# One layer: gated mixer branches, top-4 expert routing, embedding gate, final norm

A Trainium2 kernel in raw Bass, and a series of changes to it. Each change is traced through the code, then its result is given.

The kernel runs one layer over 256 tokens, held as two tiles of 128 partitions, with one hand-written program per engine and semaphores for every order between them. Weight halves arrive in a ring of `NB = 4` slots; for each half before `SPLIT` the scalar engine copies the high part, GpSimd subtracts to get the low part, and the tensor engine works from both; the `pg` halves are used whole. The mixer's results pass through eight PSUM banks guarded by `filled` and `drained`, and the residual is summed in `x`, which is loaded again (`x_reloaded`) before the mixer's output is added. The expert loop makes 32 passes of 64 slots, plus overflow passes, accumulating in four `ACC` banks. The tail adds those banks to `x`, normalises, transposes into `hT`, forms a sigmoid gate for `yproj`, adds the product to `x` and applies the final norm.

## The inputs

The reference program's inputs, by name, type and shape:

~~~text
x: float32 [1, 256, 1024]
p: float32 [1, 1, 256, 256]
mix_norm: float32 [1, 1024]
w_in: float32 [1, 1024, 7184]
sgu_ln_g: float32 [1, 1024]
sgu_ln_b: float32 [1, 1024]
sgu_w: float32 [1, 8, 128, 128]
sgu_b: float32 [1, 8, 128]
conv_w: float32 [1, 4, 2048]
conv_b: float32 [1, 2048]
dt_bias: float32 [1, 16]
a_log: float32 [1, 16]
d_skip: float32 [1, 16]
ssm_norm: float32 [1, 1024]
w_branch_a: float32 [1, 1024, 1024]
w_branch_b: float32 [1, 1024, 1024]
w_out: float32 [1, 1024, 1024]
ffn_norm: float32 [1, 1024]
w_router: float32 [1, 1024, 32]
b_router: float32 [1, 32]
w1: float32 [1, 32, 1024, 2048]
b1: float32 [1, 32, 2048]
w2: float32 [1, 32, 1024, 1024]
b2: float32 [1, 32, 1024]
ple_norm: float32 [1, 1024]
w_ple_gate: float32 [1, 1024, 1024]
w_ple_proj: float32 [1, 256, 1024]
final_norm: float32 [1024]
~~~

## The kernel

This version passes the check below. Parts that the changes do not touch are left out, as marked.

~~~python
from contextlib import ExitStack
import concourse.bass as bass
from concourse import mybir
FP32 = mybir.dt.float32
FP32R = mybir.dt.float32r
I32 = mybir.dt.int32
ALU = mybir.AluOpType
ACT = mybir.ActivationFunctionType
AX = mybir.AxisListType
P = 128
D = 1024
TOKENS = 256
TT = TOKENS // P
KT = D // P
W = 512
HALVES = D // W
CHUNK = 64
SGU_HEADS = 8
HEADS = 16
HEAD_DIM = 64
GROUPS = 4
HPG = HEADS // GROUPS
GDIM = D // GROUPS
CONV_TILES = 16
TAPS = 4
B0, C0 = 8, 12
PLE = 256
E = 32
TOPK = 4
F = 1024
LIMIT = 7.0
ALPHA = 1.702
RMS_EPS = 1e-6
LN_EPS = 1e-5
BIG = 3.0e38
OFF_U, OFF_V, OFF_Z, OFF_XBC = 0, D, 2 * D, 3 * D
OFF_DT = OFF_XBC + CONV_TILES * P
OFF_GA = OFF_DT + HEADS
OFF_GB = OFF_GA + D
SLOTS = 64
OVF = TOKENS * TOPK // SLOTS
W1C, W2C = KT, KT // 2
NCH = W1C + W2C
HALF = KT * TOKENS
NATURAL = ("v", "u", "z", "ga", "gb", "wa", "wb", "wo", "pg")
WEIGHTS = [("xbc", b, j) for b in range(4) for j in range(2)]
WEIGHTS += [(n, b, kh) for n in NATURAL for b in range(2) for kh in range(2)]
HALF_OF = {name: i for i, name in enumerate(WEIGHTS)}
NB = 4
FIRST_WA = HALF_OF["wa", 0, 0]
SPLIT = HALF_OF["pg", 0, 0]
# ... lines 52 to 77 left out
UNITS = unit_order()
UNIT = {name: i for i, name in enumerate(UNITS)}
BANKS = 8
ROWS = {"mix": 0, "ffn": 8, "ple": 16, "ssm": 24, "sgu_b": 32, "conv_b": 40, "conv_w": 56}
NROWS = 56 + TAPS * CONV_TILES
def build(nc, x_in, p_in, mix_norm, w_in, sgu_ln_g, sgu_ln_b, sgu_w, sgu_b, conv_w, conv_b, dt_bias,
# ... lines 84 to 86 left out
    with ctx:
        def sb(name, shape, dt=FP32):
            return ctx.enter_context(nc.sbuf_tensor(name, shape, dt))
        def sem(name):
            return ctx.enter_context(nc.semaphore(name))
        def alias(name, at, shape, dt=FP32R):
            with ExitStack() as inner:
                if at:
                    inner.enter_context(nc.sbuf_tensor(f"below_{name}", [P, at // 4], FP32))
                return inner.enter_context(nc.sbuf_tensor(name, shape, dt))
        X_AT, HT_AT = 0, TT * D * 4
        BLK_AT = HT_AT + KT * TOKENS * 4
        RING_AT = BLK_AT + NB * HALF * 4
        CHUNK_BYTES = 2 * F * 4
# ... lines 101 to 118 left out
        gb = sb("gb", [P, TT, D])
        ident = sb("ident", [P, P])
        upper = sb("upper", [P, P])
        strict = sb("strict", [P, P])
# ... lines 123 to 131 left out
        ssq = sb("ssq", [P, TT])
        rstd = sb("rstd", [P, TT])
        vstat = sb("vstat", [P, TT, 2, 6])
        vmean = sb("vmean", [P, TT, 2])
# ... lines 136 to 143 left out
        def chunk(i, a=0, n=2 * F):
            return wring[:, i, a:a + n]
# ... lines 146 to 157 left out
        def flat(t):
            return t[:, :, :].rearrange("p a b -> p (a b)")
# ... lines 160 to 168 left out
        b1_all = flat(gb)[0:E, :]
        xn = ga
        g_sb, sig_sb, lin_sb, act_sb = (xc[:, i * W:(i + 1) * W] for i in range(4))
        actT = xc[:, 2048:2560]
# ... lines 173 to 179 left out
        NJ = E + OVF + 1
        def table(at, n, rows=P):
            return hc[0:rows, at:at + n]
# ... lines 183 to 201 left out
        banks = [ctx.enter_context(nc.psum_tensor(f"bank{i}", [P, W], FP32)) for i in range(BANKS)]
        ACC = [[banks[t * 2 + dh] for dh in range(2)] for t in range(TT)]
        GLU, LIN, YB, TB = banks[4:8]
# ... lines 205 to 225 left out
        ms_done = sem("ms_done")
        rstd_done = sem("rstd_done")
        xn_done = sem("xn_done")
        tap_done = sem("tap_done")
        conv_done = sem("conv_done")
# ... lines 231 to 279 left out
        acc_done = sem("acc_done")
        x2_done = sem("x2_done")
        x3_done = sem("x3_done")
        tail_filled = sem("tail_filled")
        tail_hT = sem("tail_hT")
        tail_gate = sem("tail_gate")
        tail_sig = sem("tail_sig")
        out_ready = sem("out_ready")
        stored = sem("stored")
        def bank_of(name):
            return banks[UNIT[name] % BANKS]
        def wait_filled(eng, name):
            i = UNIT[name]
            eng.wait_ge(filled[i % BANKS], i // BANKS + 1)
        def wait_empty(eng, name):
            i = UNIT[name]
            if i >= BANKS:
                eng.wait_ge(drained[i % BANKS], i // BANKS)
        def wait_taken(eng, *names):
            for name in names:
                i = UNIT[name]
                eng.wait_ge(drained[i % BANKS], i // BANKS + 1)
        def all_of(kind):
            return [n for n in UNITS if n[0] == kind]
        def full(name):
            return filled[UNIT[name] % BANKS]
        def empty(name):
            return drained[UNIT[name] % BANKS]
        def weights_used(eng, i):
            kind, b, part = WEIGHTS[i]
            if kind == "xbc":
                wait_filled(eng, (kind, b, part))
            elif part == 0:
                eng.wait_ge(row_half_used, 2 * NATURAL.index(kind) + b + 1)
            else:
                wait_filled(eng, (kind, b, 1))
        def high(i):
            return (blk_hi1 if i < FIRST_WA else blk_hi2)[:, i % NB, :]
        def seg4(ap):
            return ap.rearrange("p (a b) -> p a b", b=P)
        def bcast(ap, shape):
            return ap.to_broadcast(shape)
        block = ctx.enter_context(nc.Block())
        @block.sync
        def _(sp):
# ... lines 325 to 337 left out
            def load(dst, src, done):
                sp.dma_start(dst, src).then_inc(done, 16)
# ... lines 340 to 360 left out
            def chunk_src(e, c):
                if c < W1C:
                    return w1[0, e, c * P:(c + 1) * P, :]
                r = (c - W1C) * 2 * P
                return w2[0, e, r:r + 2 * P, :].rearrange("(k p) n -> p k n", p=P)
            def chunk_dst(c):
                if c < W1C:
                    return wring[:, c, :]
                return wring[:, c, :].rearrange("p (k n) -> p k n", k=2)
            def load_chunk(c):
                sp.dma_start(chunk_dst(c), chunk_src(0, c)).then_inc(loaded[c], 16)
# ... lines 372 to 412 left out
            for t in range(TT):
                sp.wait_ge(out_ready, t + 1)
                sp.dma_start(out[0, t * P:(t + 1) * P, :], xn[:, t, :]).then_inc(stored, 16)
            sp.wait_ge(stored, 16 * TT)
        @block.gpsimd
        def _(pool):
            nc.gpsimd.memset(ident[:], 0.0)
            nc.gpsimd.memset(upper[:], 1.0)
            nc.gpsimd.memset(strict[:], 1.0)
            nc.gpsimd.memset(ones[:], 1.0)
            nc.gpsimd.iota(slot_id[:].rearrange("p (a s) -> p a s", a=2), pattern=[[0, 2], [1, SLOTS]], base=0,
                           channel_multiplier=0, allow_small_or_imprecise_dtypes=True)
            nc.gpsimd.iota(row_id[:], pattern=[[0, 1]], base=0, channel_multiplier=1,
                           allow_small_or_imprecise_dtypes=True).then_inc(pool_step, 1)
            pool.wait_ge(pool_step, 1)
            nc.gpsimd.affine_select(out=ident[:], in_=ident[:], compare_op=ALU.not_equal, fill=1.0, base=0,
                                    pattern=[[-1, P]], channel_multiplier=1)
            nc.gpsimd.affine_select(out=upper[:], in_=upper[:], compare_op=ALU.is_ge, fill=0.0, base=0,
                                    pattern=[[1, P]], channel_multiplier=-1)
            nc.gpsimd.affine_select(out=strict[:], in_=strict[:], compare_op=ALU.is_ge, fill=0.0, base=-1,
                                    pattern=[[1, P]], channel_multiplier=-1).then_inc(consts, 1)
            def subtract(dst, raw, hi, done):
                nc.gpsimd.tensor_tensor(dst, raw, hi.bitcast(FP32), ALU.subtract).then_inc(done, 1)
            for i in range(SPLIT):
                if i == HALF_OF["xbc", 3, 0]:
                    pool.wait_ge(wdt_high, 1)
                    subtract(wdt_lo[:], wdt.rearrange("p k h -> p (k h)"), wdt_hi[:], wdt_low)
                pool.wait_ge(blk_high, i + 1)
                subtract(blk_lo[:, i % NB, :], blk[:, i % NB, :], high(i), blk_low)
        @block.tensor
        def _(pe):
            mm = nc.tensor.matmul
            def transposes(name, parts):
                wait_empty(pe, name)
                bank = bank_of(name)
                for i, part in enumerate(parts):
                    k, m = part.shape
                    last = nc.tensor.transpose(bank[0:m, i * P:i * P + k], part, ident[0:k, 0:k])
                last.then_inc(full(name), 1)
            def dense(name, lhsT, rhs):
                wait_empty(pe, name)
                n = len(lhsT)
                for k in range(n):
                    last = mm(bank_of(name)[:, :], lhsT[k], rhs[k], start=(k == 0), stop=(k == n - 1))
                last.then_inc(full(name), 1)
            def three(out, lhs, rhs, start, stop):
                mm(out, lhs[1], rhs[0], start=start, stop=False)
                mm(out, lhs[0], rhs[0], start=False, stop=False)
                return mm(out, lhs[0], rhs[1], start=False, stop=stop)
# ... lines 462 to 482 left out
            for t in range(TT):
                pe.wait_ge(xn_done, t + 1)
                for h in range(2):
                    transposes(("xT", t, h), [v[:, t, (4 * h + i) * P:(4 * h + i + 1) * P] for i in range(4)])
# ... lines 487 to 563 left out
            def y_diag(c, hf):
                name = ("yd", c, hf)
                pe.wait_ge(decay_done, c * GROUPS + 2 * hf + 2)
                wait_empty(pe, name)
                for i in range(8):
                    h = 8 * hf + i
                    last = mm(bank_of(name)[:, i * HEAD_DIM:(i + 1) * HEAD_DIM], decay[c][:, h, :],
                              xdt[:, c, h * HEAD_DIM:(h + 1) * HEAD_DIM], start=True, stop=True)
                last.then_inc(full(name), 1)
            def y_off(hf):
                name = ("yo", hf)
                wait_taken(pe, ("state", hf))
                wait_empty(pe, name)
                for i in range(2):
                    g = 2 * hf + i
                    last = mm(bank_of(name)[:, i * GDIM:(i + 1) * GDIM], xbcT[:, C0 + g, P:2 * P],
                              state[:, g * GDIM:(g + 1) * GDIM], start=True, stop=True)
                last.then_inc(full(name), 1)
# ... lines 582 to 606 left out
            def embed(b):
                for t in range(TT):
                    dense(("pp", b, t), [pT[:, k, t * P:(t + 1) * P] for k in range(2)],
                          [wpp[:, k, b * W:(b + 1) * W] for k in range(2)])
# ... lines 611 to 618 left out
            for t in range(TT):
                pe.wait_ge(xn_done, TT + t + 1)
                for h in range(2):
                    transposes(("fT", t, h), [xn[:, t, (4 * h + i) * P:(4 * h + i + 1) * P] for i in range(4)])
            wait_taken(pe, *all_of("fT"))
            name = ("logit",)
# ... lines 625 to 641 left out
            def gather(wait):
                wait()
                for k in range(KT):
                    for t in range(TT):
                        last = mm(YB[:, k * SLOTS:(k + 1) * SLOTS], xn[:, t, k * P:(k + 1) * P], sel[:, t, :],
                                  start=(t == 0), stop=(t == TT - 1))
                last.then_inc(gathered, 1)
            def scatter(wait):
                wait()
                for t in range(TT):
                    for dh in range(2):
                        last = mm(ACC[t][dh][:, :], selgT[dh * SLOTS:(dh + 1) * SLOTS, t, :],
                                  y_sb[dh * SLOTS:(dh + 1) * SLOTS, :], start=False, stop=True, skip_group_check=True)
                return last
            def expert(j, more):
                pe.wait_ge(xg_done, j + (1 + more))
                for c in range(W1C):
                    pe.wait_ge(loaded[c], 16 * j + 16)
                    for bank, off in ((GLU, 0), (LIN, F)):
                        for dh in range(2):
                            last = mm(bank[dh * SLOTS:(dh + 1) * SLOTS, :], xgT[:, c, :],
                                      wring[:, c, off + dh * W:off + (dh + 1) * W], start=(c == 0), stop=False)
                    last.then_inc(chunk_used, 1)
                pe.wait_ge(aux_done, j + 1)
                for bank, off in ((GLU, 0), (LIN, F)):
                    for dh in range(2):
                        last = mm(bank[dh * SLOTS:(dh + 1) * SLOTS, :], esel, b1_all[:, off + dh * W:off + (dh + 1) * W],
                                  start=False, stop=True)
                last.then_inc(hid_filled, 1)
                def copied_out():
                    pe.wait_ge(y_copied, j + 1)
                    pe.wait_ge(selT_done, j + 1)
                scatter(copied_out)
                gather(lambda: pe.wait_ge(sel_done, j + (2 + more)))
                pe.wait_ge(actv_done, j + 1)
                for i in range(4):
                    last = nc.tensor.transpose(TB[:, i * P:(i + 1) * P], act_sb[:, i * P:(i + 1) * P], ident[:])
                last.then_inc(actT_filled, 1)
                pe.wait_ge(xg_done, j + (2 + more))
                pe.wait_ge(actT_done, j + 1)
                for c in range(W2C):
                    pe.wait_ge(loaded[W1C + c], 16 * j + 16)
                    for kk in range(2):
                        f = 2 * c + kk
                        for dh in range(2):
                            a = (f % 4) * P + (f // 4) * SLOTS
                            last = mm(YB[dh * SLOTS:(dh + 1) * SLOTS, :], actT[:, a:a + SLOTS],
                                      wring[:, W1C + c, kk * D + dh * W:kk * D + (dh + 1) * W],
                                      start=(f == 0), stop=(f == KT - 1))
                    last.then_inc(chunk_used, 1)
                for t in range(TT):
                    last = nc.tensor.transpose(TB[:, t * P:(t + 1) * P], selg[:, t, :], ident[:])
                last.then_inc(selT_filled, 1)
            pe.wait_ge(gate_done, 1)
            for t in range(TT):
                last = nc.tensor.transpose(TB[0:E, t * P:(t + 1) * P], gj[:, t, 0:E], ident[:])
            last.then_inc(gateT_filled, 1)
            pe.wait_ge(late_loaded, 16 * 3)
            gather(lambda: pe.wait_ge(sel_done, 1))
            pe.wait_ge(gateT_done, 1)
            for t in range(TT):
                for dh in range(2):
                    mm(ACC[t][dh][:, :], gateT[:, t * P:(t + 1) * P], b2_all[:, dh * W:(dh + 1) * W], start=True, stop=True)
            with pe.Fori(0, E) as j:
                expert(j, 0)
            pe.wait_ge(extra_done, 1)
            n = pe.value_load(n_extra[0:1, 0:1], min_val=0, max_val=OVF - 1)
            with pe.If(n > 0):
                pe.wait_ge(selT_done, E + 1)
                for t in range(TT):
                    last = mm(TB[0:E, 0:1], mask[:, t, :], ones[:, 0:1], start=(t == 0), stop=(t == TT - 1))
                last.then_inc(ovf_mm, 1)
                pe.wait_ge(ovf_dve, 1)
                mm(TB[0:E, 1:2], upper[0:E, 0:E], ecnt[:, 1:2], start=True, stop=True).then_inc(ovf_mm, 1)
                for t in range(TT):
                    last = nc.tensor.transpose(TB[0:E, P + t * P:P + (t + 1) * P], rj[:, t, 0:E], ident[:])
                last.then_inc(ovf_mm, 1)
                pe.wait_ge(ovf_dve, 3)
                for t in range(TT):
                    mm(TB[:, 384 + t * OVF:384 + (t + 1) * OVF], rankT[:, t * P:(t + 1) * P], onehot[:, E:E + OVF],
                       start=True, stop=True)
                    mm(TB[:, 416 + t * OVF:416 + (t + 1) * OVF], gateT[:, t * P:(t + 1) * P], onehot[:, E:E + OVF],
                       start=True, stop=True)
                mm(TB[0:1, 448:448 + OVF], row_id[:], onehot[:, E:E + OVF], start=True, stop=True).then_inc(ovf_mm, 1)
                pe.wait_ge(ovf_dve, 5)
                pe.wait_ge(y_copied, E + 1)
                gather(lambda: pe.wait_ge(sel_done, E + 2))
                with pe.Fori(0, n) as q:
                    expert(q + E, 1)
            pe.wait_ge(y_copied, n + (E + 1))
            pe.wait_ge(selT_done, n + (E + 1))
            scatter(lambda: None).then_inc(acc_done, 1)
            for t in range(TT):
                pe.wait_ge(xn_done, 2 * TT + t + 1)
                for h in range(2):
                    for i in range(4):
                        last = nc.tensor.transpose(banks[4 + 2 * t + h][:, i * P:(i + 1) * P],
                                                   xn[:, t, (4 * h + i) * P:(4 * h + i + 1) * P], ident[:])
                    last.then_inc(tail_filled, 1)
            pe.wait_ge(tail_hT, 4)
            for b in range(HALVES):
                for kh in range(2):
                    i = HALF_OF["pg", b, kh]
                    pe.wait_ge(blk_loaded[i % NB], 16 * (i // NB + 1))
                    for t in range(TT):
                        for kk in range(4):
                            k = 4 * kh + kk
                            last = mm(banks[2 * b + t][:, :], hT[:, k, t * P:(t + 1) * P],
                                      blk[:, i % NB, kk * W:(kk + 1) * W], start=(k == 0), stop=(k == KT - 1))
                        if kh == 1:
                            last.then_inc(tail_gate, 1)
        @block.scalar
        def _(act):
            fn = nc.scalar.activation
            def split(i):
                act.wait_ge(blk_loaded[i % NB], 16 * (i // NB + 1))
                fn(high(i), blk[:, i % NB, :], ACT.Copy).then_inc(blk_high, 1)
            def square_sums(wait, n, junk):
                for t in range(TT):
                    wait(t)
                    fn(junk[:, t, :], x[:, t, :], ACT.Square, accum_out=ssq[:, t:t + 1]).then_inc(ssq_done, 1)
                act.wait_ge(ms_done, n + 1)
                fn(rstd[:], ssq[:], ACT.Sqrt).then_inc(rstd_done, 1)
            square_sums(lambda t: act.wait_ge(x_loaded[t], 16), 0, u)
            def taps(b, j):
                name = ("xbc", b, j)
                wait_filled(act, name)
                for c in range(2):
                    ct = 4 * b + 2 * j + c
                    wcol = ROWS["conv_w"] + (TAPS - 1) * CONV_TILES + ct
                    last = fn(xbcT[:, ct, :], bank_of(name)[:, c * TOKENS:(c + 1) * TOKENS], ACT.Identity,
                              bias=paramT[:, ROWS["conv_b"] + ct:ROWS["conv_b"] + ct + 1], scale=paramT[:, wcol:wcol + 1])
                last.then_inc(tap_done, 1)
            def conv_sigmoid(b, j):
                act.wait_ge(conv_done, 2 * b + j + 1)
                ct = 4 * b + 2 * j
                fn(bank_of(("xbc", b, j))[:, :], xbcT[:, ct:ct + 2, :].rearrange("p c t -> p (c t)"),
                   ACT.Sigmoid).then_inc(sig_done, 1)
            split(0)
            split(1)
            for t in range(TT):
                for h in range(2):
                    wait_taken(act, ("xT", t, h))
                    cols = (slice(None), slice(4 * h, 4 * h + 4), slice(t * P, (t + 1) * P))
                    fn(a_hi[cols], hT[cols], ACT.Copy).then_inc(act_high, 1)
            split(2)
            split(3)
            act.wait_ge(small_loaded, 16 * 6)
            fn(wdt_hi[:], wdt.rearrange("p k h -> p (k h)"), ACT.Copy).then_inc(wdt_high, 1)
            wait_taken(act, ("param",))
            order = [(b, j) for b in range(4) for j in range(2)]
            for i, bj in enumerate(order):
                if i:
                    split(i + 3)
                taps(*bj)
                if i:
                    conv_sigmoid(*order[i - 1])
            conv_sigmoid(*order[-1])
            act.wait_ge(dt_neg, 1)
            fn(dtx[:, 2], dtx[:, 1], ACT.Exp).then_inc(dt_exp, 1)
            fn(alog[:], alog[:], ACT.Exp)
            act.wait_ge(dt_one, 1)
            fn(dtx[:, 4], dtx[:, 3], ACT.Ln).then_inc(dt_ln, 1)
            def split_ahead(kind, b):
                for kh in range(2):
                    i = HALF_OF[kind, b, kh] + NB - 1
                    if i < SPLIT:
                        split(i)
            def natural(kind, func, dst):
                for b in range(HALVES):
                    if kind in NATURAL:
                        split_ahead(kind, b)
                    for t in range(TT):
                        wait_filled(act, (kind, b, t))
                        fn(dst[:, t, b * W:(b + 1) * W], bank_of((kind, b, t))[:, :], func).then_inc(empty((kind, b, t)), 1)
            def high_parts(kind, dst):
                for t in range(TT):
                    for h in range(2):
                        name = (kind, t, h)
                        wait_filled(act, name)
                        fn(dst[:, 4 * h:4 * h + 4, t * P:(t + 1) * P], seg4(bank_of(name)[:, :]),
                           ACT.Copy).then_inc(act_high, 1)
            def copy(name, dst, src=None):
                wait_filled(act, name)
                fn(dst, bank_of(name)[:, :] if src is None else src, ACT.Copy).then_inc(empty(name), 1)
            natural("v", ACT.Gelu, v)
            for c in range(TT):
                for h in range(2):
                    copy(("xs", c, h), xs[:, c, h * W:(h + 1) * W])
            copy(("bn",), bnat.rearrange("p g n -> p (g n)"))
            act.wait_ge(acs_done, 1)
            fn(edec[:], acs[:], ACT.Exp).then_inc(edec_done, 1)
            act.wait_ge(v_var, 1)
            fn(rstd[:], ssq[:], ACT.Sqrt).then_inc(v_rstd, 1)
            natural("u", ACT.Gelu, u)
            for c in range(TT):
                for g in range(GROUPS):
                    wait_taken(act, ("seg", c, g))
                    d = decay[c][:, g * HPG:(g + 1) * HPG, :]
                    fn(d, d, ACT.Exp).then_inc(dexp_done, 1)
            for b in range(HALVES):
                split_ahead("z", b)
                for t in range(TT):
                    wait_filled(act, ("z", b, t))
                    fn(z[:, t, b * W:(b + 1) * W], bank_of(("z", b, t))[:, :], ACT.Sigmoid).then_inc(zsig_done, 1)
            for h in range(2):
                copy(("state", h), state[:, h * W:(h + 1) * W])
            split_ahead("ga", 0)
            for t in range(TT):
                act.wait_ge(y_done, t + 1)
                for g in range(GROUPS):
                    last = fn(xbcT[:, t * GROUPS + g, :], z[:, t, g * GDIM:(g + 1) * GDIM], ACT.Square,
                              accum_out=yssq[:, t, g:g + 1])
                last.then_inc(yssq_done, 1)
            act.wait_ge(yms_done, 1)
            fn(yssq[:], yssq[:], ACT.Sqrt).then_inc(yrstd_done, 1)
            for b in range(HALVES):
                if b:
                    split_ahead("ga", b)
                for t in range(TT):
                    name = ("ga", b, t)
                    wait_filled(act, name)
                    fn(ga[:, t, b * W:(b + 1) * W], bank_of(name)[:, :], ACT.Sigmoid).then_inc(empty(name), 1)
            high_parts("yaT", b_hi)
            natural("gb", ACT.Sigmoid, gb)
            split_ahead("wa", 0)
            wait_filled(act, ("gb", 1, 1))
            for t in range(TT):
                for h in range(2):
                    wait_taken(act, ("ybT", t, h))
                    cols = (slice(None), slice(4 * h, 4 * h + 4), slice(t * P, (t + 1) * P))
                    fn(a_hi[cols], ybT[cols], ACT.Copy).then_inc(act_high, 1)
            split_ahead("wa", 1)
            split_ahead("wb", 0)
            split_ahead("wb", 1)
            def embed(b):
                for t in range(TT):
                    copy(("pp", b, t), yproj[:, t, b * W:(b + 1) * W])
            copy(("pT",), pT, bank_of(("pT",))[:, :].rearrange("p (k t) -> p k t", k=2))
            split_ahead("wo", 0)
            embed(0)
            high_parts("mT", b_hi)
            square_sums(lambda t: wait_taken(act, ("wo", 0, t), ("wo", 1, t)), 1, junk)
            embed(1)
            act.wait_ge(neg_max, 1)
            for t in range(TT):
                last = fn(ex[:, t, :], lg[:, t, 0:E], ACT.Exp, bias=ngm[:, t:t + 1])
            last.then_inc(lexp_done, 1)
            def expert(j):
                act.wait_ge(g_done, j + 1)
                fn(sig_sb, g_sb, ACT.Sigmoid, scale=ALPHA).then_inc(msig_done, 1)
                act.wait_ge(chunk_used, NCH * j + NCH)
                fn(y_sb, YB[:, :], ACT.Copy).then_inc(y_copied, 1)
            with act.Fori(0, E) as j:
                expert(j)
            act.wait_ge(extra_done, 1)
            n = act.value_load(n_extra[0:1, 0:1], min_val=0, max_val=OVF - 1)
            with act.If(n > 0):
                with act.Fori(0, n) as q:
                    expert(q + E)
            square_sums(lambda t: act.wait_ge(x2_done, t + 1), 2, junk)
            for b in range(HALVES):
                for t in range(TT):
                    act.wait_ge(tail_gate, 2 * b + t + 1)
                    fn(v[:, t, b * W:(b + 1) * W], banks[2 * b + t][:, :], ACT.Sigmoid).then_inc(tail_sig, 1)
            square_sums(lambda t: act.wait_ge(x3_done, t + 1), 3, junk)
        @block.vector
        def _(dve):
            ts, tt, stt = nc.vector.tensor_scalar, nc.vector.tensor_tensor, nc.vector.scalar_tensor_tensor
            cp = nc.vector.tensor_copy
            steps = [0]
            def link(ins):
                steps[0] += 1
                ins.then_inc(dve_step, 1)
                dve.wait_ge(dve_step, steps[0])
            def norm(n, dst, wait=None):
                dve.wait_ge(ssq_done, TT * (n + 1))
                link(ts(ssq[:], ssq[:], 1.0 / D, RMS_EPS, ALU.mult, ALU.add))
                nc.vector.reciprocal(ssq[:], ssq[:]).then_inc(ms_done, 1)
                dve.wait_ge(rstd_done, n + 1)
                if dst is not None:
                    for t in range(TT):
                        ts(dst[:, t, :], x[:, t, :], rstd[:, t:t + 1], None, ALU.mult).then_inc(xn_done, 1)
            def scaled(name, dst, row, t, h, done=None):
                gain = paramT[:, row + 4 * h:row + 4 * h + 4].unsqueeze(2).to_broadcast([P, 4, P])
                wait_filled(dve, name)
                tt(dst[:, 4 * h:4 * h + 4, t * P:(t + 1) * P], seg4(bank_of(name)[:, :]), gain, ALU.mult).then_inc(empty(name), 1)
            osteps = [0]
            def olink(ins):
                osteps[0] += 1
                ins.then_inc(ovf_step, 1)
                dve.wait_ge(ovf_step, osteps[0])
            norm(0, v)
            wait_filled(dve, ("param",))
            cp(paramT[:], bank_of(("param",))[:, 0:NROWS]).then_inc(empty(("param",)), 1)
            wait_taken(dve, ("param",))
            for t in range(TT):
                for h in range(2):
                    scaled(("xT", t, h), hT, ROWS["mix"], t, h)
            def low_parts(kind, raw, hi, lo, n):
                for t in range(TT):
                    for h in range(2):
                        n += 1
                        dve.wait_ge(act_high, n)
                        cols = (slice(None), slice(4 * h, 4 * h + 4), slice(t * P, (t + 1) * P))
                        if raw is not None:
                            tt(lo[cols], raw[cols], hi[cols].bitcast(FP32), ALU.subtract).then_inc(act_low, 1)
                        else:
                            name = (kind, t, h)
                            tt(lo[cols], seg4(bank_of(name)[:, :]), hi[cols].bitcast(FP32),
                               ALU.subtract).then_inc(empty(name), 1)
# ... lines 953 to 965 left out
            def conv_silu(b, j, n):
                name = ("xbc", b, j)
                dve.wait_ge(sig_done, n + 1)
                ct = 4 * b + 2 * j
                both = xbcT[:, ct:ct + 2, :].rearrange("p c t -> p (c t)")
                tt(both, both, bank_of(name)[:, :], ALU.mult).then_inc(empty(name), 1)
# ... lines 972 to 983 left out
            dve.wait_ge(dt_exp, 1)
            ts(one, e_, 1.0, None, ALU.add).then_inc(dt_one, 1)
            dve.wait_ge(dt_one, 1)
            link(stt(tmp, one, -1.0, e_, ALU.add, ALU.subtract))
# ... lines 988 to 1002 left out
            link(last)
            link(ts(ssq[:], vmean[:, :, 1], LN_EPS, None, ALU.add))
            nc.vector.reciprocal(ssq[:], ssq[:]).then_inc(v_var, 1)
            link(nc.vector.memset(sgu_wT[CHUNK:P, :, 0:CHUNK], 0.0))
# ... lines 1007 to 1018 left out
            def heads(ap):
                return ap.rearrange("p (h n) -> p h n", n=HEAD_DIM)
            def per_head(ap):
                return ap.unsqueeze(2).to_broadcast([P, ap.shape[1], HEAD_DIM])
# ... lines 1023 to 1032 left out
            for t in range(TT):
                last = ts(v[:, t, :], v[:, t, :], vmean[:, t, 0:1], rstd[:, t:t + 1], ALU.subtract, ALU.mult)
            link(last)
            for t in range(TT):
# ... lines 1037 to 1056 left out
            def segments(c, g):
                name = ("seg", c, g)
                wait_filled(dve, name)
                for r in range(HPG):
                    h = g * HPG + r
                    last = ts(decay[c][:, h, :], bank_of(name)[:, r * P:(r + 1) * P], acs[:, c, 0, h:h + 1], 0.0,
                              ALU.subtract, ALU.min)
                last.then_inc(empty(name), 1)
            def decays(c, g, n):
                dve.wait_ge(dexp_done, n + 1)
                d = decay[c][:, g * HPG:(g + 1) * HPG, :]
                tt(d, d, cbm[:, c, g, :].unsqueeze(1).to_broadcast([P, HPG, P]), ALU.mult).then_inc(decay_done, 1)
# ... lines 1069 to 1103 left out
            for t in range(TT):
                zg = z[:, t, :].rearrange("p (g n) -> p g n", g=GROUPS)
                tt(zg, zg, yssq[:, t, :].unsqueeze(2).to_broadcast([P, GROUPS, GDIM]), ALU.mult).then_inc(yb_done, 1)
            low_parts("yaT", None, b_hi, b_lo, 4)
            wait_taken(dve, *all_of("ga"), *all_of("gb"))
            def gate_a(b):
                for t in range(TT):
                    name = ("wa", b, t)
                    cols = ga[:, t, b * W:(b + 1) * W]
                    wait_filled(dve, name)
                    tt(cols, cols, bank_of(name)[:, :], ALU.mult).then_inc(empty(name), 1)
# ... lines 1115 to 1121 left out
            for name in all_of("wb"):
# ... lines 1123 to 1127 left out
                tt(ga[:, t, cols], ga[:, t, cols], gb[:, t, cols], ALU.add).then_inc(merged, 1)
            low_parts("mT", None, b_hi, b_lo, 12)
            dve.wait_ge(x_reloaded, 16 * TT)
            for name in all_of("wo"):
# ... lines 1132 to 1134 left out
                tt(cols, cols, bank_of(name)[:, :], ALU.add).then_inc(empty(name), 1)
            norm(1, xn)
            for t in range(TT):
                for h in range(2):
# ... lines 1139 to 1148 left out
            link(last)
            ts(ngm, top[:, :, 0], -1.0, None, ALU.mult).then_inc(neg_max, 1)
            link(cp(rep[:, :, 0:TOPK], top[:, :, 0:TOPK]))
            for t in range(TT):
# ... lines 1153 to 1155 left out
            nc.vector.memset(rj[:, :, E:NJ], -1.0)
            cp(onehot[:, 0:E], ident[0:E, 0:E])
            dve.wait_ge(mask_done, 1)
            dve.wait_ge(lexp_done, 1)
# ... lines 1160 to 1166 left out
            link(stt(rj[:, :, 0:E], rank[:, 0:TT * E].rearrange("p (t e) -> p t e", t=TT), 1.0, mask, ALU.add, ALU.mult))
            link(ts(rj[:, :, 0:E], rj[:, :, 0:E], -1.0, None, ALU.add))
            def select(j):
                for t in range(TT):
                    last = ts(sel[:, t, :], slot_id[:, 0:SLOTS], rj[:, t, bass.ds(j, 1)], None, ALU.is_equal)
                last.then_inc(sel_done, 1)
            def take_gathered():
                tt(xgT, YB[:, :].rearrange("p (k s) -> p k s", k=KT),
                   paramT[:, ROWS["ffn"]:ROWS["ffn"] + KT].unsqueeze(2).to_broadcast([P, KT, SLOTS]), ALU.mult).then_inc(xg_done, 1)
            select(0)
            link(cp(cnt, rank[0:1, 2 * E:3 * E]))
            link(ts(cov, cnt, float(SLOTS), None, ALU.is_gt))
            for m in (2, 3):
                link(stt(cov, cnt, float(m * SLOTS), cov, ALU.is_gt, ALU.add))
# ... lines 1181 to 1190 left out
            def expert(j, more):
                select(j + 1)
                ts(esel, ones[0:E, 0:SLOTS], onehot[:, bass.ds(j, 1)], None, ALU.mult)
                for t in range(TT):
                    last = ts(selg[:, t, :], slot_id[:], rj[:, t, bass.ds(j, 1)], gj[:, t, bass.ds(j, 1)],
                              ALU.is_equal, ALU.mult)
                last.then_inc(aux_done, 1)
                dve.wait_ge(hid_filled, j + 1)
                ts(g_sb, GLU[:, :], LIMIT, None, ALU.min).then_inc(g_done, 1)
                ts(lin_sb, LIN[:, :], LIMIT, -LIMIT, ALU.min, ALU.max).then_inc(loop_step, 1)
                dve.wait_ge(loop_step, 2 * j + 1)
                stt(act_sb, lin_sb, 1.0, g_sb, ALU.add, ALU.mult).then_inc(loop_step, 1)
                dve.wait_ge(loop_step, 2 * j + 2)
                dve.wait_ge(msig_done, j + 1)
                tt(act_sb, act_sb, sig_sb, ALU.mult).then_inc(actv_done, 1)
                dve.wait_ge(gathered, j + (2 + more))
                take_gathered()
                dve.wait_ge(actT_filled, j + 1)
                cp(actT, TB[:, :]).then_inc(actT_done, 1)
                dve.wait_ge(selT_filled, j + 1)
                cp(selgT.rearrange("p t s -> p (t s)"), TB[:, 0:TT * P]).then_inc(selT_done, 1)
            with dve.Fori(0, E) as j:
                expert(j, 0)
            n = dve.value_load(n_extra[0:1, 0:1], min_val=0, max_val=OVF - 1)
            with dve.If(n > 0):
                dve.wait_ge(ovf_mm, 1)
                olink(cp(ecnt[:, 0:1], TB[0:E, 0:1]))
                olink(ts(ecnt[:, 1:2], ecnt[:, 0:1], float(SLOTS), None, ALU.is_gt))
                olink(stt(ecnt[:, 1:2], ecnt[:, 0:1], 2.0 * SLOTS, ecnt[:, 1:2], ALU.is_gt, ALU.add))
                stt(ecnt[:, 1:2], ecnt[:, 0:1], 3.0 * SLOTS, ecnt[:, 1:2], ALU.is_gt, ALU.add).then_inc(ovf_dve, 1)
                dve.wait_ge(ovf_mm, 3)
                dve.wait_ge(ovf_dve, 1)
                olink(cp(ecnt[:, 2:3], TB[0:E, 1:2]))
                olink(tt(estart, ecnt[:, 2:3], ecnt[:, 1:2], ALU.subtract))
                olink(ts(ecnt[:, 3:4], estart, float(SLOTS), None, ALU.mult))
                olink(ts(ohtmp, slot_id[0:E, 0:OVF], estart, None, ALU.is_ge))
                stt(onehot[:, E:E + OVF], slot_id[0:E, 0:OVF], ecnt[:, 2:3], ohtmp, ALU.is_lt, ALU.mult).then_inc(ovf_dve, 1)
                ts(rankT, TB[0:E, P:P + TOKENS], ecnt[:, 3:4], None, ALU.add).then_inc(ovf_dve, 1)
                olink(ts(ofs, slot_id[:, 0:OVF], -float(SLOTS), -float(SLOTS), ALU.mult, ALU.add))
                dve.wait_ge(ovf_mm, 4)
                for t in range(TT):
                    tt(rj[:, t, E:E + OVF], TB[:, 384 + t * OVF:384 + (t + 1) * OVF], ofs, ALU.add)
                    last = cp(gj[:, t, E:E + OVF], TB[:, 416 + t * OVF:416 + (t + 1) * OVF])
                last.then_inc(ovf_dve, 1)
                cp(ids[:], TB[0:1, 448:448 + OVF]).then_inc(ovf_dve, 1)
                dve.wait_ge(ovf_dve, 5)
                select(E)
                dve.wait_ge(gathered, E + 2)
                take_gathered()
                with dve.Fori(0, n) as q:
                    expert(q + E, 1)
            dve.wait_ge(acc_done, 1)
            for t in range(TT):
                for dh in range(2):
                    cols = x[:, t, dh * W:(dh + 1) * W]
                    last = tt(cols, cols, ACC[t][dh][:, :], ALU.add)
                last.then_inc(x2_done, 1)
            norm(2, xn)
            for t in range(TT):
                for h in range(2):
                    gain = paramT[:, ROWS["ple"] + 4 * h:ROWS["ple"] + 4 * h + 4].unsqueeze(2).to_broadcast([P, 4, P])
                    dve.wait_ge(tail_filled, 2 * t + h + 1)
                    tt(hT[:, 4 * h:4 * h + 4, t * P:(t + 1) * P], seg4(banks[4 + 2 * t + h][:, :]), gain, ALU.mult).then_inc(tail_hT, 1)
            for b in range(HALVES):
                for t in range(TT):
                    cols = slice(b * W, (b + 1) * W)
                    dve.wait_ge(tail_sig, 2 * b + t + 1)
                    link(tt(v[:, t, cols], v[:, t, cols], yproj[:, t, cols], ALU.mult))
                    last = tt(x[:, t, cols], x[:, t, cols], v[:, t, cols], ALU.add)
                    if b == HALVES - 1:
                        last.then_inc(x3_done, 1)
            norm(3, None)
            for t in range(TT):
                stt(xn[:, t, :], x[:, t, :], rstd[:, t:t + 1], fnorm, ALU.mult, ALU.mult).then_inc(out_ready, 1)
_INS = ["x", "p", "mix_norm", "w_in", "sgu_ln_g", "sgu_ln_b", "sgu_w", "sgu_b", "conv_w", "conv_b", "dt_bias", "a_log",
        "d_skip", "ssm_norm", "w_branch_a", "w_branch_b", "w_out", "ffn_norm", "w_router", "b_router", "w1", "b1", "w2",
        "b2", "ple_norm", "w_ple_gate", "w_ple_proj", "final_norm"]
_OUTS = [((1, TOKENS, D), "float32")]
def kernel(**inputs):
    import numpy as _np
    import concourse.bacc as _bacc
    from concourse import mybir as _mybir
    from concourse.bass_utils import run_bass_kernel_spmd as _run
    nc = _bacc.Bacc("TRN2", target_bir_lowering=False, num_devices=1)
    arrays, args = {}, []
    for name in _INS:
        a = _np.ascontiguousarray(inputs[name])
        arrays[f"in_{name}_dram"] = a
        args.append(nc.dram_tensor(f"in_{name}_dram", a.shape, _mybir.dt.from_np(a.dtype), kind="ExternalInput").ap())
    for i, (shape, dtype) in enumerate(_OUTS):
        dt = _mybir.dt.from_np(_np.dtype(dtype))
        args.append(nc.dram_tensor(f"out_{i}_dram", shape, dt, kind="ExternalOutput").ap())
    build(nc, *args)
    r = _run(nc, [arrays], core_ids=[0])
    return r.results[0]["out_0_dram"]
~~~

## The check

Each version is built for the chip and then run in the instruction-level simulator with its race detector on. The run must end, and the outputs must be finite and agree with the reference within bounds. A version can fail by a data race (a PSUM bank conflict among them), a semaphore race, a deadlock, NaN or inf, wrong values, a read of memory that it has not written, or a refusal by the build. The simulator fills memory that was never written with NaN and refuses most reads of bytes that still belong to an earlier tile.

## Change 1, to the kernel above

~~~diff
--- before.py
+++ after.py
@@ -732,7 +732,7 @@
             pe.wait_ge(selT_done, n + (E + 1))
             scatter(lambda: None).then_inc(acc_done, 1)
             for t in range(TT):
-                pe.wait_ge(xn_done, 2 * TT + t + 1)
+                pe.wait_ge(x2_done, t + 1)
                 for h in range(2):
                     for i in range(4):
                         last = nc.tensor.transpose(banks[4 + 2 * t + h][:, i * P:(i + 1) * P],
@@ -778,12 +778,12 @@
                 fn(bank_of(("xbc", b, j))[:, :], xbcT[:, ct:ct + 2, :].rearrange("p c t -> p (c t)"),
                    ACT.Sigmoid).then_inc(sig_done, 1)
             split(0)
-            split(1)
             for t in range(TT):
                 for h in range(2):
                     wait_taken(act, ("xT", t, h))
                     cols = (slice(None), slice(4 * h, 4 * h + 4), slice(t * P, (t + 1) * P))
                     fn(a_hi[cols], hT[cols], ACT.Copy).then_inc(act_high, 1)
+            split(1)
             split(2)
             split(3)
             act.wait_ge(small_loaded, 16 * 6)
@@ -900,10 +900,12 @@
                 with act.Fori(0, n) as q:
                     expert(q + E)
             square_sums(lambda t: act.wait_ge(x2_done, t + 1), 2, junk)
+            act.wait_ge(rstd_done, 3)
             for b in range(HALVES):
                 for t in range(TT):
                     act.wait_ge(tail_gate, 2 * b + t + 1)
-                    fn(v[:, t, b * W:(b + 1) * W], banks[2 * b + t][:, :], ACT.Sigmoid).then_inc(tail_sig, 1)
+                    fn(v[:, t, b * W:(b + 1) * W], banks[2 * b + t][:, :], ACT.Sigmoid,
+                       scale=rstd[:, t:t + 1]).then_inc(tail_sig, 1)
             square_sums(lambda t: act.wait_ge(x3_done, t + 1), 3, junk)
         @block.vector
         def _(dve):
@@ -1245,12 +1247,12 @@
                     cols = x[:, t, dh * W:(dh + 1) * W]
                     last = tt(cols, cols, ACC[t][dh][:, :], ALU.add)
                 last.then_inc(x2_done, 1)
-            norm(2, xn)
             for t in range(TT):
                 for h in range(2):
                     gain = paramT[:, ROWS["ple"] + 4 * h:ROWS["ple"] + 4 * h + 4].unsqueeze(2).to_broadcast([P, 4, P])
                     dve.wait_ge(tail_filled, 2 * t + h + 1)
                     tt(hT[:, 4 * h:4 * h + 4, t * P:(t + 1) * P], seg4(banks[4 + 2 * t + h][:, :]), gain, ALU.mult).then_inc(tail_hT, 1)
+            norm(2, None)
             for b in range(HALVES):
                 for t in range(TT):
                     cols = slice(b * W, (b + 1) * W)
~~~

The tail transposes now wait on `x2_done`, `norm(2, None)` follows the `hT` writes, the gate sigmoid takes `rstd` as its scale, and `split(1)` follows the `a_hi` copies. Two things are to be checked: whether `xn`, when the tail transposes read it, holds the residual rows that the `rstd` scale is meant to normalise, and whether `blk_high` still counts the halves in the order `subtract` expects.

`norm(1, xn)` fills `xn[:, t, :]` with `x` times norm 1's `rstd`, ahead of the experts. `gather` reads `xn` as the expert input in every pass, so those rows stand through the expert loop. From `dve.wait_ge(acc_done, 1)` to `last.then_inc(x2_done, 1)` the vector engine writes only `x`, adding the `ACC` banks. `norm(2, None)` skips its row writes through `if dst is not None`. The wait on `x2_done` thus orders the transposes after the new `x`, but they read `xn`: rows without the expert sum, already carrying norm 1's factor.

`split` now runs for half 0, then after the four `a_hi` copies for halves 1, 2 and 3. The increments of `blk_high` still come in the order of the halves, and GpSimd waits for `i + 1` ahead of each `subtract`. This place holds.

The sigmoid then multiplies the gate sums by norm 2's `rstd`, so its argument has two norm factors on rows without the expert sum. That gate times `yproj` is added to `x`, and the output rows come out wrong.

Verdict: it gives wrong values.

Result: the version gave wrong values.

~~~text
output 0 (1, 256, 1024): relative error 1.549e-01 (under 2e-2 is asked for); farthest at (0, 24, 344): 1.647369384765625 for -0.3011291027069092
~~~

## Change 2, to the kernel above

~~~diff
--- before.py
+++ after.py
@@ -778,7 +778,6 @@
                 fn(bank_of(("xbc", b, j))[:, :], xbcT[:, ct:ct + 2, :].rearrange("p c t -> p (c t)"),
                    ACT.Sigmoid).then_inc(sig_done, 1)
             split(0)
-            split(1)
             for t in range(TT):
                 for h in range(2):
                     wait_taken(act, ("xT", t, h))
~~~

The call `split(1)` ahead of the first `a_hi` copies is removed from the scalar engine's program. Two things are to be checked: whether `blk_high` still reaches every count that the GpSimd loop over `SPLIT` waits for, and whether `high(1)` holds the copy of weight half 1 before `subtract` reads it.

GpSimd loops over `range(SPLIT)`, 40 halves, and waits for `blk_high` to reach `i + 1`. Each `split` adds 1. With all calls present they cover 0 to 3, then 4 to 10 in the taps loop, then 11 to 39 through `split_ahead`: 40 in all. Without `split(1)` there are 39, so the wait for 40 at half 39 could never be met. That fault lies at the far end of the loop.

The count carries no half number. `split(0)` brings it to 1, and the next increment, from `split(2)`, brings it to 2. That is the value GpSimd waits for at `i = 1`. It then issues `subtract` on `blk[:, 1, :]` and `high(1)`, which is `blk_hi1[:, 1, :]` because 1 is below `FIRST_WA = 28`.

Only `split(1)` would have filled that slot by then. `split(2)` writes slot 2, and the next call on slot 1 is `split(5)`, behind `split(3)`, `taps(0, 0)`, `split(4)` and `taps(0, 1)`. The subtraction reads a slot of `blk_hi1` that nothing has written, long before the missing fortieth count matters.

Verdict: it reads memory that it has not written, or goes out of bounds.

Result: the version read memory that it had not written, or went out of bounds.

~~~text
RuntimeError: Attempt to read data for sbuf tensor blk_hi1 (id: 14) accessed memory that's uninitialized
~~~

## Change 3, to the kernel above

~~~diff
--- before.py
+++ after.py
@@ -732,11 +732,11 @@
             pe.wait_ge(selT_done, n + (E + 1))
             scatter(lambda: None).then_inc(acc_done, 1)
             for t in range(TT):
-                pe.wait_ge(xn_done, 2 * TT + t + 1)
+                pe.wait_ge(x2_done, t + 1)
                 for h in range(2):
                     for i in range(4):
                         last = nc.tensor.transpose(banks[4 + 2 * t + h][:, i * P:(i + 1) * P],
-                                                   xn[:, t, (4 * h + i) * P:(4 * h + i + 1) * P], ident[:])
+                                                   x[:, t, (4 * h + i) * P:(4 * h + i + 1) * P], ident[:])
                     last.then_inc(tail_filled, 1)
             pe.wait_ge(tail_hT, 4)
             for b in range(HALVES):
@@ -778,12 +778,12 @@
                 fn(bank_of(("xbc", b, j))[:, :], xbcT[:, ct:ct + 2, :].rearrange("p c t -> p (c t)"),
                    ACT.Sigmoid).then_inc(sig_done, 1)
             split(0)
-            split(1)
             for t in range(TT):
                 for h in range(2):
                     wait_taken(act, ("xT", t, h))
                     cols = (slice(None), slice(4 * h, 4 * h + 4), slice(t * P, (t + 1) * P))
                     fn(a_hi[cols], hT[cols], ACT.Copy).then_inc(act_high, 1)
+            split(1)
             split(2)
             split(3)
             act.wait_ge(small_loaded, 16 * 6)
@@ -900,10 +900,12 @@
                 with act.Fori(0, n) as q:
                     expert(q + E)
             square_sums(lambda t: act.wait_ge(x2_done, t + 1), 2, junk)
+            act.wait_ge(rstd_done, 3)
             for b in range(HALVES):
                 for t in range(TT):
                     act.wait_ge(tail_gate, 2 * b + t + 1)
-                    fn(v[:, t, b * W:(b + 1) * W], banks[2 * b + t][:, :], ACT.Sigmoid).then_inc(tail_sig, 1)
+                    fn(v[:, t, b * W:(b + 1) * W], banks[2 * b + t][:, :], ACT.Sigmoid,
+                       scale=rstd[:, t:t + 1]).then_inc(tail_sig, 1)
             square_sums(lambda t: act.wait_ge(x3_done, t + 1), 3, junk)
         @block.vector
         def _(dve):
@@ -1245,12 +1247,12 @@
                     cols = x[:, t, dh * W:(dh + 1) * W]
                     last = tt(cols, cols, ACC[t][dh][:, :], ALU.add)
                 last.then_inc(x2_done, 1)
-            norm(2, xn)
             for t in range(TT):
                 for h in range(2):
                     gain = paramT[:, ROWS["ple"] + 4 * h:ROWS["ple"] + 4 * h + 4].unsqueeze(2).to_broadcast([P, 4, P])
                     dve.wait_ge(tail_filled, 2 * t + h + 1)
                     tt(hT[:, 4 * h:4 * h + 4, t * P:(t + 1) * P], seg4(banks[4 + 2 * t + h][:, :]), gain, ALU.mult).then_inc(tail_hT, 1)
+            norm(2, None)
             for b in range(HALVES):
                 for t in range(TT):
                     cols = slice(b * W, (b + 1) * W)
~~~

The tail transposes read `x` after `x2_done`, `norm(2, None)` follows the `hT` writes, the gate sigmoid is scaled by `rstd`, and `split(1)` follows the `a_hi` copies. Two things are to be checked: whether `rstd[:, t:t + 1]` scales the same token rows that `banks[2 * b + t]` holds, and whether `ms_done` and `rstd_done` advance without a circular wait among the engines.

Token `t * P + p` sits in partition `p` of `x[:, t, :]`, and `ssq` and `rstd` hold its statistic at `[p, t]`. The gate matmul takes `hT[:, k, t * P:(t + 1) * P]` as `lhsT`, so row `p` of `banks[2 * b + t]` is that same token. `hT` now holds `x` times the feature gain; the `rstd` factor is constant along a token's sum and can be taken outside it. The Trainium skill's ScalarE page gives `func(scale * in + bias)` with a per-partition scale, so `rstd[:, t:t + 1]` restores norm 2 up to rounding.

The transposes now wait for `x2_done`, and the vector engine raises that before waiting for `tail_filled` 1 to 4. Their banks 4 to 7 have been read by then: the tensor engine has waited for the last `y_copied`, and the vector engine's expert reads stand ahead of `x2_done` in its program. It then enters `norm(2, None)`: `ssq_done` reaches 6 from the third pair of squares, `ms_done` becomes 3, and the `Sqrt` of the third `square_sums` makes `rstd_done` 3. That releases both engines; the sigmoids then need `tail_gate`, whose matmuls need only `tail_hT` at 4 and loaded weights. No wait points back.

`split(1)` still raises `blk_high` between halves 0 and 2. The `a_hi` copies now ahead of it wait for the vector engine's `xT` reads, which wait for transposes of `v` and not for a weight half.

Verdict: it passes the check.

Result: the version passed the check.
